# A change to a kernel

A Trainium2 kernel in Tile. Each change is traced through the code before it is run; then its result is given, and at the end why.

## The inputs

From the reference program:

~~~python
D_MODEL = 1024
BATCH = 1
SEQ = 1024
DEPTH = 1
CTX_LEN = 256
GRID_W = 64
EPS = 1e-6
SSD_EXPAND = 2
D_INNER = SSD_EXPAND * D_MODEL
HEAD_DIM = 64
N_HEADS = D_INNER // HEAD_DIM
N_GROUPS = 8
HEADS_PER_GROUP = N_HEADS // N_GROUPS
D_STATE = 128
D_CONV = 5
CHUNK = 128
DT_MIN = 1e-3
DT_MAX = 1e-1
GS = N_GROUPS * D_STATE
CONV_DIM = D_INNER + 2 * GS
FFT_WIDTH = D_MODEL
FFT_GROUPS = 8
FFT_GROUP_DIM = FFT_WIDTH // FFT_GROUPS
N_BRANCH = 2
DT_START = CONV_DIM
Z_START = DT_START + 2 * N_HEADS
FFT_START = Z_START + D_INNER
GATE_START = FFT_START + FFT_WIDTH
IN_WIDTH = GATE_START + N_BRANCH * D_MODEL
SSD_IN_WIDTH = Z_START
D_FF = 256 * ((8 * D_MODEL + 3 * 256 - 1) // (3 * 256))
kernel_name = 'hybrid_ssd_fourier_dit_block'
_first_inputs = setup_inputs
_narrow_inputs = setup_inputs
~~~

The reference program's inputs, by name, type and shape:

~~~text
x: float32 [1, 1024, 1024]
c: float32 [1, 1024]
ctx: float32 [1, 256, 1024]
c_ctx: float32 [1024]
w_ada: float32 [1, 1024, 6144]
b_ada: float32 [1, 6144]
norm1_g: float32 [1, 1024]
w_in: float32 [1, 1024, 9280]
conv_w: float32 [1, 5, 4096]
conv_b: float32 [1, 4096]
dt_bias: float32 [1, 2, 32]
a_log: float32 [1, 2, 32]
d_skip: float32 [1, 32]
ssd_norm_g: float32 [1, 2048]
w_ssd_out: float32 [1, 2048, 1024]
w_fft_out: float32 [1, 1024, 1024]
w_o: float32 [1, 1024, 1024]
norm2_g: float32 [1, 1024]
w_ffn_in: float32 [1, 1024, 5632]
w_ffn_out: float32 [1, 2816, 1024]
final_g: float32 [1024]
~~~

## The kernel

This version passes the check below. Parts that the changes do not touch are left out, as marked.

~~~python
import math
from contextlib import ExitStack
import numpy as np
import concourse.bass as bass
import concourse.tile as tile
from concourse import mybir
F32 = mybir.dt.float32
F32R = mybir.dt.float32r
AF = mybir.ActivationFunctionType
ALU = mybir.AluOpType
PSUM = bass.MemoryType.PSUM
P = 128
D = 1024
KT = D // P
L = 1024
LC = 256
NT = L // P
NTA = (L + LC) // P
NG = 8
HPG = 4
HD = 64
NFF = 22
EPS = 1e-6
V_C, V_CC, V_N1, V_N2, V_BA, V_CW, V_CB, V_SG = 0, 8, 16, 24, 32, 80, 240, 272
NV = 288
def half_cols():
    cols = []
    for i in range(8):
        if i == 0:
            cols.append([0, 1, 2, 3, 32, 63, 62, 61])
        else:
            cols.append([4 * i + q for q in range(4)] + [64 - 4 * i - q for q in range(4)])
    return cols
def tables():
# ... lines 35 to 50 left out
    def stage_c(blk, sign):
# ... lines 52 to 56 left out
        for j, (r, c) in enumerate(outs):
            ci, cn = blk.index(c), blk.index((-c) % 64)
            for q in range(16):
                if sign > 0:
                    t[q * 8 + ci, j] += cas16[neg[r], q]
                    t[q * 8 + cn, j] += cas16[r, q]
                else:
                    t[q * 8 + cn, j] += cas16[neg[r], q]
                    t[q * 8 + ci, j] -= cas16[r, q]
# ... lines 66 to 120 left out
def build(nc, tc, h, o, hook=None, stop=None):
    es = ExitStack()
    with es:
        _build(nc, tc, h, o, hook, stop, es)
def _build(nc, tc, h, o, hook, stop, es):
    def scratch(name, shape):
        t = tc.dram_tile(list(shape), F32, name=name)
        if hook is not None:
            hook(name, t)
        return t
    def pool(name, side="left", bufs=1, space=None):
        kw = {} if space is None else dict(space=space)
        return tc.tile_pool(name=name, bufs=bufs, side=side, reuse_waits="tile", **kw)
    s_x = [scratch(f"s_x{g}", [P, 2, NTA, P]) for g in range(NG)]
# ... lines 135 to 145 left out
    misc = const.tile([P, 6, P], F32, name="misc")
    nc.sync.dma_start(out=misc, in_=h["t_misc"].rearrange("p (a b) -> p a b", b=P))
    ident, tri_f, tri_b, e127, e0, ones = [misc[:, i, :] for i in range(6)]
    vecs = const.tile([P, NV], F32, name="vecs")
    nc.sync.dma_start(out=vecs, in_=h["vecs"])
    nhalf = const.tile([P, 16], F32, name="nhalf")
    nc.vector.memset(nhalf, -0.5)
    onec = const.tile([P, 1], F32, name="onec")
    nc.vector.memset(onec, 1.0 / D)
    ada = const.tile([P, 16, 2], F32, name="ada")
    sc1 = const.tile([P, 2, KT], F32, name="sc1")
    sv = const.tile([P, 2, KT], F32, name="sv")
    svt = const.tile([P, 2 * KT], F32, name="svt")
    ada2 = const.tile([P, 16], F32, name="ada2")
    sc2 = const.tile([P, 8], F32, name="sc2")
    wstack = ExitStack()
    wp = wstack.enter_context(pool("wp", "left"))
    NRAW, NHL = 2, 3
    def wload(src, cols=1024):
        raw = wp.tile([P, 1024], F32, name="wraw", bufs=NRAW)
        nc.sync.dma_start(out=raw[:, :cols], in_=src)
        return wsplit(raw, cols)
    def wsplit(raw, cols=1024):
        hi = wp.tile([P, 1024], F32R, name="whi", bufs=NHL)
        lo = wp.tile([P, 1024], F32R, name="wlo", bufs=NHL)
        nc.scalar.copy(out=hi[:, :cols], in_=raw[:, :cols])
        nc.gpsimd.tensor_tensor(out=lo[:, :cols], in0=raw[:, :cols], in1=hi[:, :cols].bitcast(F32), op=ALU.subtract)
        return hi, lo
    def mm3(ps, a, b, start, stop):
        nc.tensor.matmul(ps, lhsT=a[0], rhs=b[0], start=start, stop=False)
        nc.tensor.matmul(ps, lhsT=a[0], rhs=b[1], start=False, stop=False)
        nc.tensor.matmul(ps, lhsT=a[1], rhs=b[0], start=False, stop=stop)
    def mm3m(dsts, a, start, stop):
        for i, j in ((0, 0), (0, 1), (1, 0)):
            for ps, b in dsts:
                nc.tensor.matmul(ps, lhsT=a[i], rhs=b[j], start=start and (i, j) == (0, 0),
                                 stop=stop and (i, j) == (1, 0))
    right = ExitStack()
    hpool = right.enter_context(pool("hpool", "right"))
    h_hi = [hpool.tile([P, L], F32R, name=f"hhi{k}") for k in range(KT)]
    h_lo = [hpool.tile([P, L], F32R, name=f"hlo{k}") for k in range(KT)]
    dpool = right.enter_context(pool("dpool", "right"))
    dt_all = dpool.tile([P, NTA, 64], F32, name="dt_all")
    a_all = dpool.tile([P, NTA, 64], F32, name="a_all")
    wst_all = dpool.tile([P, NTA, 64], F32, name="wst_all")
    ea_all = dpool.tile([P, NT, 64], F32, name="ea_all")
    decp = dpool.tile([P, 9, 2, 32], F32, name="decp")
    rows = dpool.tile([P, 160], F32, name="rows")
# ... lines 194 to 196 left out
    hc_hi = [hcpool.tile([P, LC], F32R, name=f"hchi{k}") for k in range(KT)]
    hc_lo = [hcpool.tile([P, LC], F32R, name=f"hclo{k}") for k in range(KT)]
    ppm = phA.enter_context(pool("ppm", "left", space=PSUM))
    def in_ps():
        return ppm.tile([P, 512], F32, name="mm", bufs=3)
    def in_k(pss, w, k, ctx):
        sl = slice(k * P, k * P + P)
        dst = [(pss[0], (h_hi[k][:, 0:512], h_lo[k][:, 0:512])), (pss[1], (h_hi[k][:, 512:], h_lo[k][:, 512:]))]
        if ctx:
            dst.append((pss[2][:, :LC], (hc_hi[k], hc_lo[k])))
        mm3m(dst, (w[0][:, sl], w[1][:, sl]), k == 0, k == KT - 1)
    with pool("p0", "right") as p0, pool("pp0", "left", space=PSUM) as pp0:
        nc.vector.tensor_scalar(out=svt, in0=vecs[:, 0:16], scalar1=0.5, scalar2=None, op0=ALU.mult)
        th = p0.tile([P, 16], F32, name="th")
        nc.scalar.activation(out=th, in_=svt, func=AF.Tanh)
        nc.vector.scalar_tensor_tensor(out=sv.rearrange("p a b -> p (a b)"), in0=th, scalar=1.0, in1=svt,
                                       op0=ALU.add, op1=ALU.mult)
        xt = [p0.tile([P, L], F32, name=f"xt{k}") for k in range(KT)]
        ct = p0.tile([P, KT, LC], F32, name="ct")
        wa = {}
        def ada_load(hf, k):
            w = wa[(hf, k)] = p0.tile([P, 2, 512], F32, name="wa", bufs=5)
            nc.sync.dma_start(out=w, in_=h["wada1"][hf, k].rearrange("p (a b) -> p a b", a=2))
        def ada_k(hf, k):
            if (hf, k) not in wa:
                ada_load(hf, k)
            w = wa.pop((hf, k))
            for s in range(2):
                nc.tensor.matmul(gv[hf][s][:2, :], lhsT=sv[:, :, k], rhs=w[:, s, :], start=(k == 0), stop=(k == KT - 1))
        ada_load(0, 0)
        nc.sync.dma_start(out=ct, in_=h["cT"])
        ada_load(0, 1)
        for k in range(KT):
            nc.sync.dma_start(out=xt[k], in_=h["xT"][k])
            if k % 2 and k < 6:
                ada_load(0, 2 + k // 2)
        def sumsq(src, n, name):
            acc = p0.tile([P, n], F32, name=name)
            for k in range(KT):
                sq = acc if k == 0 else p0.tile([P, L], F32, name="sq", bufs=2)[:, :n]
                nc.scalar.activation(out=sq, in_=src(k), func=AF.Square)
                if k:
                    nc.vector.tensor_tensor(out=acc, in0=acc, in1=sq, op=ALU.add)
            return acc
        def rstd(sqacc, nt):
            cps = pp0.tile([P, 512], F32, name="cps", tag="cps", bufs=1)
            for t in range(nt):
                nc.tensor.matmul(cps[:, t:t + 1], lhsT=sqacc[:, t * P:(t + 1) * P], rhs=onec, start=True, stop=True)
            ms = p0.tile([P, 16], F32, name="ms", bufs=2)
            nc.vector.tensor_scalar(out=ms[:, :nt], in0=cps[:, :nt], scalar1=EPS, scalar2=None, op0=ALU.add)
            rs = p0.tile([P, 16], F32, name="rs", bufs=2)
            nc.gpsimd.tensor_tensor(out=rs[:, :nt], in0=ms[:, :nt], in1=nhalf[:, :nt], op=ALU.pow)
            return rs
        def rstd_bcast(rs, t0, nt):
            dg = p0.tile([P, L], F32, name="sq", bufs=2)[:, :512].rearrange("p (a b) -> p a b", b=P)
            for t in range(nt):
                nc.vector.tensor_scalar(out=dg[:, t, :], in0=ident, scalar1=rs[:, t0 + t:t0 + t + 1], scalar2=None, op0=ALU.mult)
            bc = in_ps()
            nc.tensor.matmul(bc[:, :nt * P], lhsT=ones, rhs=dg[:, :nt, :], start=True, stop=True)
            return bc
        def ada_end(hf):
            gr = p0.tile([2, 2, 512], F32, name="gr", bufs=1)
            tp = pp0.tile([P, 512], F32, name="gtr", tag="cps", bufs=1)
            for s in (1, 0):
                nc.scalar.copy(out=gr[:, s, :], in_=gv[hf][1 - s][:2, :])
            for s in (1, 0):
                for q in range(4):
                    nc.tensor.transpose(tp[:, (4 * s + q) * 2:(4 * s + q) * 2 + 2], gr[:, s, q * P:q * P + P], ident[:2, :2])
            for s in (1, 0):
                c0 = 8 * s + 4 * hf
                nc.vector.tensor_tensor(out=ada[:, c0:c0 + 4, :], in0=tp[:, 8 * s:8 * s + 8].rearrange("p (a b) -> p a b", b=2),
                                        in1=vecs[:, V_BA + c0:V_BA + c0 + 4, None].to_broadcast([P, 4, 2]), op=ALU.add)
            ks = slice(4 * hf, 4 * hf + 4)
            nc.vector.scalar_tensor_tensor(out=sc1[:, :, ks], in0=ada[:, 8 + 4 * hf:12 + 4 * hf, :].rearrange("p k b -> p b k"), scalar=1.0,
                                           in1=vecs[:, None, V_N1 + 4 * hf:V_N1 + 4 * hf + 4].to_broadcast([P, 2, 4]),
                                           op0=ALU.add, op1=ALU.mult)
        def normed(k):
            for hf in range(2):
                sl = slice(512 * hf, 512 * hf + 512)
                nc.vector.tensor_tensor(out=xt[k][:, sl], in0=xt[k][:, sl], in1=bcs[hf], op=ALU.mult)
        def modulated(k):
            nc.vector.tensor_scalar(out=xt[k], in0=xt[k], scalar1=sc1[:, 0, k:k + 1], scalar2=ada[:, k, 0:1],
                                    op0=ALU.mult, op1=ALU.add)
            nc.scalar.copy(out=h_hi[k], in_=xt[k])
            nc.vector.tensor_tensor(out=h_lo[k], in0=xt[k], in1=h_hi[k].bitcast(F32), op=ALU.subtract)
            cm = ct[:, k, :]
            nc.vector.tensor_scalar(out=cm, in0=cm, scalar1=sc1[:, 1, k:k + 1], scalar2=ada[:, k, 1:2],
                                    op0=ALU.mult, op1=ALU.add)
            nc.scalar.copy(out=hc_hi[k], in_=cm)
            nc.gpsimd.tensor_tensor(out=hc_lo[k], in0=cm, in1=hc_hi[k].bitcast(F32), op=ALU.subtract)
        gv = [[pp0.tile([P, 512], F32, name="gv", bufs=4) for _ in range(2)] for _ in range(2)]
        with tc.manual_schedule(engines={mybir.EngineType.PE}):
            ada_k(0, 0)
            csq = sumsq(lambda k: ct[:, k, :], LC, "csq")
            rsc = rstd(csq, 2)
            ada_k(0, 1)
            ada_k(0, 2)
            bcc = rstd_bcast(rsc, 0, 2)
            sqacc = sumsq(lambda k: xt[k], L, "sqacc")
            for k in range(KT):
                nc.vector.tensor_tensor(out=ct[:, k, :], in0=ct[:, k, :], in1=bcc[:, :LC], op=ALU.mult)
            for k in range(3, 6):
                ada_k(0, k)
            rs = rstd(sqacc, NT)
            for k in range(6, 8):
                ada_k(0, k)
            bcs = [rstd_bcast(rs, t0, 4) for t0 in (0, 4)]
            for k in range(4):
                normed(k)
            ada_k(1, 0)
            ada_end(0)
            ada_k(1, 1)
            for k in range(4):
                modulated(k)
            for k in range(2, 5):
                ada_k(1, k)
            for k in range(4, KT):
                normed(k)
            w0 = wload(h["wxbc"][0])
            for k in range(5, 8):
                ada_k(1, k)
            pss0 = [in_ps() for _ in range(3)]
            in_k(pss0, w0, 0, True)
            ada_end(1)
            for k in range(4, KT):
                modulated(k)
            for k in range(1, KT):
                in_k(pss0, w0, k, True)
    if hook is not None:
        hook("h_hi", h_hi)
        hook("h_lo", h_lo)
        hook("hc_hi", hc_hi)
        hook("hc_lo", hc_lo)
    if stop == "0":
        phA.close(); right.close()
        wstack.close()
        return
    pa = phA.enter_context(pool("pa", "right"))
    ppa = phA.enter_context(pool("ppa", "left", space=PSUM))
    NPAD = 2
    pads = [pa.tile([P, 1286], F32, name=f"pad{i}") for i in range(NPAD)]
    for pd in pads:
        nc.vector.memset(pd[:, 0:2], 0.0)
        nc.vector.memset(pd[:, 1026:1028], 0.0)
        nc.vector.memset(pd[:, 1284:1286], 0.0)
    cwh = pa.tile([P, 192], F32, name="cwh")
    nc.vector.tensor_scalar(out=cwh, in0=vecs[:, V_CW:V_CW + 192], scalar1=0.5, scalar2=None, op0=ALU.mult)
    cst = {}
    csl = {}
    for nm in ("tr", "mm"):
        ppa.tile([P, 512], F32, name=nm, bufs=2 if nm == "tr" else 3)
    nmm = [0]
    def a_ps(n):
        nmm[0] += 1
        return [ppa.tile([P, 512], F32, name="mm", bufs=3) if nmm[0] % 2 else in_ps() for _ in range(n)]
    def a_transposes(b, part):
        kind = "x" if b < 16 else "b"
        if part == 0:
            cst[b] = pa.tile([P, NTA, P], F32, name="cst", bufs=2)
        q0, nq = ((0, 4), (4, 4), (8, 2))[part]
        tp = ppa.tile([P, 4, P], F32, name="tr", bufs=2)
        for q in range(nq):
            c0 = (q0 + q) * P if q0 < 8 else 1026 + q * P
            nc.tensor.transpose(tp[:, q, :], csl[b][:, c0:c0 + P], ident)
        nc.scalar.copy(out=cst[b][:, q0:q0 + nq, :], in_=tp[:, :nq, :])
        if part == 2:
            nc.sync.dma_start(out=s_x[b // 2][:, b % 2] if kind == "x" else s_bt[b - 16], in_=cst.pop(b))
    def phase_a_block(b):
        kind = "x" if b < 16 else ("b" if b < 24 else "c")
        n = 1024 if kind == "c" else 1282
        if b == 0:
            pss = pss0
        else:
            w = wload(h["wxbc"][b])
            pss = a_ps(2 if kind == "c" else 3)
            for k in range(KT):
                in_k(pss, w, k, kind != "c")
                if k in (1, 3, 5) and 0 <= b - 2 < 24:
                    a_transposes(b - 2, k // 2)
        pd = pads[b % NPAD]
        nc.scalar.copy(out=pd[:, 2:514], in_=pss[0])
        nc.scalar.copy(out=pd[:, 514:1026], in_=pss[1])
        if kind != "c":
            nc.scalar.copy(out=pd[:, 1028:1284], in_=pss[2][:, :LC])
        v = pa.tile([P, 1282], F32, name="cv", bufs=2)
        nc.vector.tensor_scalar(out=v[:, :n], in0=pd[:, 0:n], scalar1=cwh[:, 5 * b:5 * b + 1],
# ... lines 383 to 386 left out
        s_ = pa.tile([P, 1282], F32, name="csl", bufs=3)
        csl[b] = s_
        nc.scalar.activation(out=s_[:, :n], in_=v[:, :n], func=AF.Tanh)
        nc.vector.scalar_tensor_tensor(out=s_[:, :n], in0=s_[:, :n], scalar=1.0, in1=v[:, :n], op0=ALU.add, op1=ALU.mult)
        if kind == "c":
# ... lines 392 to 395 left out
    def ada_step(i):
        piece, k = i // KT, i % KT
        if k == 0:
            ada_acc[0] = pa.tile([P, 1024], F32, name="aacc", bufs=1)
        acc = ada_acc[0]
        w = pa.tile([P, 1024], F32, name="wa2", bufs=2)
        nc.sync.dma_start(out=w, in_=h["wada2"][piece, k])
        if k == 0:
            nc.vector.tensor_scalar(out=acc, in0=w, scalar1=sv[:, 0, 0:1], scalar2=None, op0=ALU.mult)
        else:
            nc.vector.scalar_tensor_tensor(out=acc, in0=w, scalar=sv[:, 0, k:k + 1], in1=acc, op0=ALU.mult, op1=ALU.add)
        if k == KT - 1:
            if piece in (0, 3):
                for q in range(2):
                    row = pa.tile([1, 512], F32, name="grow", bufs=1)
                    cps = ppa.tile([P, 512], F32, name="tr", bufs=2)
                    nc.tensor.matmul(cps[:1, :], lhsT=ones[:, 0:1], rhs=acc[:, 512 * q:512 * q + 512], start=True, stop=True)
                    nc.scalar.copy(out=row, in_=cps[:1, :])
                    nc.sync.dma_start(out=s_g[piece // 3][:, 512 * q:512 * q + 512], in_=row)
            else:
                cps = ppa.tile([P, 512], F32, name="tr", bufs=2)
# ... lines 417 to 420 left out
    def phase_dt():
        raw = pa.tile([P, 512], F32, name="wdraw")
        nc.sync.dma_start(out=raw, in_=h["wdt"])
        whi = pa.tile([P, KT, 64], F32R, name="wdhi")
        wlo = pa.tile([P, KT, 64], F32R, name="wdlo")
        rawv = raw.rearrange("p (a b) -> p a b", b=64)
        nc.scalar.copy(out=whi, in_=rawv)
        nc.gpsimd.tensor_tensor(out=wlo, in0=rawv, in1=whi.bitcast(F32), op=ALU.subtract)
        pss = a_ps(3)
        for k in range(KT):
            mm3m([(pss[0][:64], (h_hi[k][:, 0:512], h_lo[k][:, 0:512])),
                  (pss[1][:64], (h_hi[k][:, 512:], h_lo[k][:, 512:])),
                  (pss[2][:64, :LC], (hc_hi[k], hc_lo[k]))], (whi[:, k, :], wlo[:, k, :]), k == 0, k == KT - 1)
        dT = pa.tile([64, 1282], F32, name="dT", tag="cv", bufs=2)
        nc.scalar.copy(out=dT[:, 0:512], in_=pss[0][:64])
        nc.scalar.copy(out=dT[:, 512:1024], in_=pss[1][:64])
        nc.scalar.copy(out=dT[:, 1024:1280], in_=pss[2][:64, :LC])
        u = pa.tile([P, NTA, 64], F32, name="du")
        for q0 in (0, 5):
            tp = ppa.tile([P, 512], F32, name="tr", bufs=2)
# ... lines 441 to 445 left out
        N = NTA * 64
        T = [pa.tile([P, N], F32, name=f"dt{i}") for i in range(4)]
        e, r, pq, acc = T
        nc.vector.scalar_tensor_tensor(out=e, in0=uf, scalar=-1.0, in1=uf, op0=ALU.mult, op1=ALU.min)
        nc.scalar.activation(out=e, in_=e, func=AF.Exp)
        nc.vector.tensor_scalar(out=r, in0=e, scalar1=2.0, scalar2=None, op0=ALU.add)
        nc.vector.reciprocal(out=r, in_=r)
# ... lines 453 to 461 left out
        ae = pa.tile([P, 64], F32, name="ae")
        nc.scalar.activation(out=ae, in_=rows[:, 64:128], func=AF.Exp)
        da = e.rearrange("p (a b) -> p a b", b=64)
        nc.vector.scalar_tensor_tensor(out=da, in0=dt_all, scalar=-1.0, in1=ae[:, None, :].to_broadcast([P, NTA, 64]),
                                       op0=ALU.mult, op1=ALU.mult)
        for d, tri in ((0, tri_f), (1, tri_b)):
            ps = ppa.tile([P, 512], F32, name="tr", bufs=2)
            nc.tensor.matmul(ps[:, :320], lhsT=tri, rhs=da[:, :, 32 * d:32 * d + 32], start=True, stop=True)
            nc.scalar.copy(out=a_all[:, :, 32 * d:32 * d + 32], in_=ps[:, :320].rearrange("p (a b) -> p a b", b=32))
        ex = acc.rearrange("p (a b) -> p a b", b=64)
        for d, sel in ((0, e127), (1, e0)):
            ps = ppa.tile([P, 512], F32, name="tr", bufs=2)
            nc.tensor.matmul(ps[:, :320], lhsT=sel, rhs=a_all[:, :, 32 * d:32 * d + 32], start=True, stop=True)
            psv = ps[:, :320].rearrange("p (a b) -> p a b", b=32)
            nc.vector.tensor_tensor(out=ex[:, :, 32 * d:32 * d + 32], in0=psv, in1=a_all[:, :, 32 * d:32 * d + 32], op=ALU.subtract)
            order = [8, 9, 0, 1, 2, 3, 4, 5, 6] if d == 0 else [9, 8, 7, 6, 5, 4, 3, 2, 1]
            for i, c_ in enumerate(order):
                nc.scalar.activation(out=decp[:, i, d, :], in_=psv[:, c_, :], func=AF.Exp)
        nc.scalar.activation(out=ex, in_=ex, func=AF.Exp)
        nc.vector.tensor_tensor(out=wst_all, in0=dt_all, in1=ex, op=ALU.mult)
        nc.scalar.activation(out=ea_all, in_=a_all[:, :NT, :], func=AF.Exp)
        ar = pa.tile([64, NT, P], F32, name="ar", tag="cst", bufs=2)
        for q0 in (0, 4):
            tp = ppa.tile([P, 4, P], F32, name="tr", bufs=2)
            for q in range(4):
                nc.tensor.transpose(tp[:64, q, :], a_all[:, q0 + q, :], ident)
            nc.scalar.copy(out=ar[:, q0:q0 + 4, :], in_=tp[:64])
        for d in range(2):
            for g in range(NG):
# ... lines 491 to 508 left out
    for nm, shape, bufs in (("bh", [P, 2, P], 4), ("xwf", [P, 256], 2), ("xwb", [P, 256], 2), ("ust", [P, 256], 2), ("gt", [P, 512], 2)):
        pb.tile(shape, F32, name=nm, bufs=bufs)
    def fill_ps():
        return ppb.tile([P, 512], F32, name="fill", bufs=3)
    zs_of = {}
    def tm_units(wi):
        w = [wload(h["wzf"][wi, kh]) for kh in range(2)]
        for t in range(NT):
            ps = fill_ps()[:, :256]
            for k in range(KT):
                hi, lo = w[k // 4]
                wsl = slice((k % 4) * 256, (k % 4) * 256 + 256)
                tsl = slice(t * P, t * P + P)
                mm3(ps, (h_hi[k][:, tsl], h_lo[k][:, tsl]), (hi[:, wsl], lo[:, wsl]), k == 0, k == KT - 1)
            if wi < NG:
                z = pb.tile([P, 256], F32, name="zs", bufs=11)
                nc.scalar.activation(out=z, in_=ps, func=AF.Tanh, scale=0.5)
                nc.vector.scalar_tensor_tensor(out=z, in0=z, scalar=1.0, in1=ps, op0=ALU.add, op1=ALU.mult)
                zs_of[(wi, t)] = z
            else:
                u = pb.tile([P, 256], F32, name="ust", bufs=2)
                nc.scalar.copy(out=u, in_=ps)
                nc.sync.dma_start(out=s_u[wi - NG][:, t, :], in_=u)
            yield
    def gate_units(j):
        hi, lo = wload(h["wgate"][j])
        pss = [fill_ps() for _ in range(2)]
        for k in range(KT):
            sl = slice(k * P, k * P + P)
            mm3m([(pss[0], (h_hi[k][:, 0:512], h_lo[k][:, 0:512])), (pss[1], (h_hi[k][:, 512:], h_lo[k][:, 512:]))],
                 (hi[:, sl], lo[:, sl]), k == 0, k == KT - 1)
            if k == KT - 1:
                for hf in range(2):
                    gt = pb.tile([P, 512], F32, name="gt", bufs=2)
                    nc.scalar.activation(out=gt, in_=pss[hf], func=AF.Tanh, scale=0.5)
                    nc.sync.dma_start(out=s_gate[j][:, 512 * hf:512 * hf + 512], in_=gt)
            if k % 2 == 1:
# ... lines 546 to 552 left out
    class Group:
        def __init__(self, g):
            self.g = g
            self.hs = slice(4 * g, 4 * g + 4)
            self.xh, self.bh = [None] * 5, [None] * 5
            self.bT, self.cT = [None] * 4, [None] * 4
            self.Sf, self.Sb = [], []
            self.yz = [None] * NT
            self.st = {}
        def load_states(self):
            for q in (4, 0, 3, 1, 2):
                t = pb.tile([P, 2, 2, P], F32, name="xh", bufs=8)
                nc.sync.dma_start(out=t, in_=s_x[self.g][:, :, 2 * q:2 * q + 2, :])
                self.xh[q] = t
                t = pb.tile([P, 2, P], F32, name="bh", bufs=4)
                nc.sync.dma_start(out=t, in_=s_bt[self.g][:, 2 * q:2 * q + 2, :])
                self.bh[q] = t
        def load_bc(self, q):
            self.bT[q] = pb.tile([P, 256], F32, name="bT", bufs=2)
            nc.sync.dma_start(out=self.bT[q], in_=s_bT[self.g][:, 256 * q:256 * q + 256])
            self.cT[q] = pb.tile([P, 256], F32, name="cT", bufs=2)
            nc.sync.dma_start(out=self.cT[q], in_=s_cT[self.g][:, 256 * q:256 * q + 256])
        def X(self, c):
            return self.xh[c // 2][:, :, c % 2, :].rearrange("p a (j e) -> p a j e", e=HD)
        def Xj(self, c, j):
            return self.xh[c // 2][:, j // 2, c % 2, (j % 2) * HD:(j % 2) * HD + HD]
        def Bt(self, c):
            return self.bh[c // 2][:, c % 2, :]
        def state_a(self, i):
            g, cf, cb = self.g, orf[i], orb[i]
            xf = pb.tile([P, 256], F32, name="xwf", bufs=2)
            xb = pb.tile([P, 256], F32, name="xwb", bufs=2)
            nc.vector.tensor_tensor(out=v4(xf), in0=self.X(cf), in1=bc4(wst_all[:, cf, self.hs]), op=ALU.mult)
            nc.gpsimd.tensor_tensor(out=v4(xb), in0=self.X(cb), in1=bc4(wst_all[:, cb, 32 + 4 * g:36 + 4 * g]), op=ALU.mult)
            self.st[i] = (xf, xb)
        def state_b(self, i):
            cf, cb = orf[i], orb[i]
            xf, xb = self.st.pop(i)
            st = ppb.tile([P, 512], F32, name="st", bufs=1)
            nc.tensor.matmul(st[:, 0:256], lhsT=self.Bt(cf), rhs=xf, start=True, stop=True)
            nc.tensor.matmul(st[:, 256:512], lhsT=self.Bt(cb), rhs=xb, start=True, stop=True)
            for d, S in ((0, self.Sf), (1, self.Sb)):
                sn = pb.tile([P, 256], F32, name=f"S{d}", bufs=9)
                sv_ = st[:, 256 * d:256 * d + 256]
                if i == 0:
                    nc.scalar.copy(out=sn, in_=sv_)
                else:
                    nc.gpsimd.tensor_tensor(out=vj(sn), in0=vj(S[-1]), in1=bcj(decp[:, i, d, self.hs]), op=ALU.mult)
                    nc.vector.tensor_tensor(out=sn, in0=sn, in1=sv_, op=ALU.add)
                S.append(sn)
        def y_load(self, c):
            if c % 2 == 0:
                self.load_bc(c // 2)
            abc = pb.tile([P, 2, HPG, P], F32, name="abc", bufs=2)
            nc.sync.dma_start(out=abc.rearrange("p a b c -> p (a b c)"),
                              in_=s_a[self.g, c].rearrange("d j l -> (d j l)")[None, :].broadcast_to([P, 1024]))
            self.abc = abc
        def y_a(self, c):
            g, abc = self.g, self.abc
            csl = slice((c % 2) * P, (c % 2) * P + P)
            cb = ppb.tile([P, 512], F32, name="cb", bufs=1)[:, :P]
            nc.tensor.matmul(cb, lhsT=self.bT[c // 2][:, csl], rhs=self.cT[c // 2][:, csl], start=True, stop=True)
            yo = ppb.tile([P, 512], F32, name="yo", bufs=1)
            nc.tensor.matmul(yo[:, 0:256], lhsT=self.cT[c // 2][:, csl], rhs=self.Sf[1 + c], start=True, stop=True)
            nc.tensor.matmul(yo[:, 256:512], lhsT=self.cT[c // 2][:, csl], rhs=self.Sb[8 - c], start=True, stop=True)
            cbl = pb.tile([P, P], F32, name="cbl", bufs=2)
            cbu = pb.tile([P, P], F32, name="cbu", bufs=2)
            nc.vector.tensor_tensor(out=cbu, in0=cb, in1=tri_b, op=ALU.mult)
            nc.vector.tensor_tensor(out=cbl, in0=cb, in1=tri_f, op=ALU.mult)
            G = pb.tile([P, HPG, P], F32, name="G", bufs=2)
            E = abc[:, 0]
            for j in range(HPG):
                hf_, hb_ = 4 * g + j, 32 + 4 * g + j
                nc.vector.tensor_scalar(out=E[:, j, :], in0=abc[:, 0, j, :], scalar1=a_all[:, c, hf_:hf_ + 1], scalar2=None,
                                        op0=ALU.subtract)
                nc.vector.scalar_tensor_tensor(out=E[:, j, :], in0=abc[:, 1, j, :], scalar=a_all[:, c, hb_:hb_ + 1],
                                               in1=E[:, j, :], op0=ALU.subtract, op1=ALU.min)
            nc.scalar.activation(out=E, in_=E, func=AF.Exp)
            for j in range(HPG):
                hf_, hb_ = 4 * g + j, 32 + 4 * g + j
                nc.scalar.activation(out=G[:, j, :], in_=cbu, func=AF.Copy, scale=dt_all[:, c, hb_:hb_ + 1])
                nc.vector.scalar_tensor_tensor(out=G[:, j, :], in0=cbl, scalar=dt_all[:, c, hf_:hf_ + 1], in1=G[:, j, :],
                                               op0=ALU.mult, op1=ALU.add)
            nc.vector.tensor_tensor(out=G, in0=E, in1=G, op=ALU.mult)
            self.G = G
            y2 = pb.tile([P, 2, HPG, HD], F32, name="y2", bufs=2)
# ... lines 639 to 641 left out
            xd = pb.tile([P, 256], F32, name="xd", bufs=2)
# ... lines 643 to 647 left out
        def y_b(self, c):
            G, xd = self.G, self.xd
            yd = ppb.tile([P, 512], F32, name="yd", bufs=1)[:, :256]
            for j in range(HPG):
                nc.tensor.matmul(yd[:, j * HD:j * HD + HD], lhsT=G[:, j, :], rhs=self.Xj(c, j), start=True, stop=True)
            if c % 2 == 0:
                self.ssq = pb.tile([P, 2], F32, name="ssq", bufs=3)
            yc = pb.tile([P, 256], F32, name="yz", bufs=4)
            nc.vector.tensor_tensor(out=yc, in0=xd, in1=yd, op=ALU.add)
            nc.vector.tensor_tensor(out=yc, in0=yc, in1=zs_of.pop((self.g, c)), op=ALU.mult)
            nc.scalar.activation(out=xd, in_=yc, func=AF.Square, accum_out=self.ssq[:, c % 2:c % 2 + 1])
            self.yz[c] = yc
            if c % 2 == 1:
                ssq = self.ssq
                nc.vector.tensor_scalar(out=ssq, in0=ssq, scalar1=1.0 / 256, scalar2=4 * EPS, op0=ALU.mult, op1=ALU.add)
                rs = pb.tile([P, 2], F32, name="grs", bufs=3)
# ... lines 664 to 666 left out
        def y_c(self, c):
            if c % 2 == 0:
                self.yst = pb.tile([P, 2, 2, P], F32, name="yst", bufs=1)
            tp = ppb.tile([P, 512], F32, name="ytr", bufs=1)
            for hh in range(2):
                nc.tensor.transpose(tp[:, hh * P:hh * P + P], self.yz[c][:, hh * P:hh * P + P], ident)
            for hh in range(2):
                gi = V_SG + 2 * self.g + hh
                nc.scalar.activation(out=self.yst[:, hh, c % 2, :], in_=tp[:, hh * P:hh * P + P], func=AF.Copy,
                                     scale=vecs[:, gi:gi + 1])
            self.yz[c] = None
            if c % 2 == 1:
# ... lines 679 to 681 left out
    def fill_stream():
        yield from tm_units(0)
        jg = 0
        for g in range(NG - 1):
            for _ in range((3, 2, 3, 2, 3, 1, 2)[g]):
                yield from gate_units(jg)
                jg += 1
            if g in (1, 3, 5, 6):
                yield from tm_units(NG + (1, 3, 5, 6).index(g))
            yield from tm_units(g + 1)
    fill = fill_stream()
    nfill = [0]
    def run_fill(n):
        while nfill[0] < n:
            nfill[0] += 1
            try:
                next(fill)
            except StopIteration:
                return
# ... lines 701 to 709 left out
    LAG = 4
    nticks = NG * NT
    groups[0].y_load(0)
    for n in range(nticks + LAG + 1):
# ... lines 714 to 723 left out
        if n < nticks:
# ... lines 725 to 727 left out
            if g + 1 < NG:
                for i in ((c,) if c < 7 else (7, 8)):
                    if i + 1 < 9:
                        groups[g + 1].state_a(i + 1)
# ... lines 732 to 745 left out
    tf = pq.tile([P, 544], F32, name="tf")
    ph, pl = [None] * 8, [None] * 8
    for i in (0, 4, 1, 5, 2, 6, 3, 7):
        ph[i] = pq.tile([P, 16, 33], F32R, name=f"ph{i}")
        pl[i] = pq.tile([P, 16, 33], F32R, name=f"pl{i}")
    xh64 = pq.tile([8, 16, 33], F32R, name="xh64")
    xl64 = pq.tile([8, 16, 33], F32R, name="xl64")
# ... lines 753 to 755 left out
    with pool("pc", "right") as pc, pool("ppc", "left", space=PSUM) as ppc:
        c64 = pc.tile([P, 8, 8], F32, name="c64")
        def stage_c_evac(b0, b1, hi, lo, np_):
            hv = [(hi[:, :, 32], lo[:, :, 32], b0[:np_, 0:16]),
                  (hi[:, :, 0:16].rearrange("p r (i n) -> p r i n", n=4), lo[:, :, 0:16].rearrange("p r (i n) -> p r i n", n=4),
                   b0[:np_, 16:272].rearrange("p (i r n) -> p r i n", r=16, n=4)),
                  (hi[:, :, 16:32].rearrange("p r (i n) -> p r i n", n=4), lo[:, :, 16:32].rearrange("p r (i n) -> p r i n", n=4),
                   b1[:np_, 0:256].rearrange("p (i r n) -> p r i n", r=16, n=4))]
            for a, b, src in hv:
                nc.scalar.copy(out=a, in_=src)
                nc.vector.tensor_tensor(out=b, in0=src, in1=a.bitcast(F32), op=ALU.subtract)
        def stage_c(lhs, kind, np_):
            b0 = ppc.tile([P, 512], F32, name="sc", bufs=4)
            b1 = ppc.tile([P, 512], F32, name="sc", bufs=4)
            nc.tensor.matmul(b0[:np_, 0:80], lhsT=lhs(0), rhs=t_c[kind][0], start=True, stop=True)
            for i in range(1, 8):
                dst = b0[:np_, 16 + 64 * i:80 + 64 * i] if i < 4 else b1[:np_, 64 * (i - 4):64 * (i - 4) + 64]
                nc.tensor.matmul(dst, lhsT=lhs(i), rhs=t_c[kind][1], start=True, stop=True)
            return b0, b1
        for pr in range(4):
            U = pc.tile([P, NT, 256], F32, name="U", bufs=2)
            nc.sync.dma_start(out=U, in_=s_u[pr])
            bt = pc.tile([P, 8, 2, 2, 64], F32, name="bt", bufs=2)
            for gg in range(2):
                at = pc.tile([P, 8, 16, 8], F32, name="at", bufs=2)
                for hf in range(2):
                    ps = ppc.tile([P, 512], F32, name="sab", bufs=4)
# ... lines 783 to 785 left out
                    if hf == 0:
                        nc.scalar.copy(out=at[:, :, 0:8, :], in_=psv)
                    else:
                        nc.vector.tensor_copy(out=at[:, :, 8:16, :], in_=psv)
                for hf in range(2):
                    ps = ppc.tile([P, 512], F32, name="sab", bufs=4)
# ... lines 792 to 795 left out
                    if hf == 0:
                        nc.scalar.copy(out=bt[:, 0:4, :, gg, :], in_=psv)
                    else:
                        nc.vector.tensor_copy(out=bt[:, 4:8, :, gg, :], in_=psv)
            nc.vector.tensor_copy(out=c64[:, :, 2 * pr:2 * pr + 2], in_=bt[:, :, 1, :, 0])
# ... lines 801 to 806 left out
    def mtile(dt=F32):
        return mp.tile([P, 512], dt, name="m", tag="m", bufs=34)
    m1 = [[None, None] for _ in range(KT)]
    with pool("pc2", "right") as pc, pool("ppc2", "left", space=PSUM) as ppc:
        f64 = pc.tile([8, L], F32, name="f64", tag="wfa", bufs=2)
        f64h = pc.tile([8, L], F32R, name="f64h")
        f64l = pc.tile([8, L], F32R, name="f64l")
        nc.sync.dma_start(out=f64, in_=h["wf64"])
        nc.vector.tensor_scalar(out=f64, in0=f64, scalar1=2.0, scalar2=None, op0=ALU.mult)
        nc.vector.tensor_copy(out=f64h, in_=f64)
        nc.vector.tensor_tensor(out=f64l, in0=f64, in1=f64h.bitcast(F32), op=ALU.subtract)
        for jd in range(8):
            ra = pc.tile([P, 1024], F32, name="wfa", bufs=2)
            rb = pc.tile([P, 1024], F32, name="wfb", bufs=2)
# ... lines 821 to 823 left out
            nc.vector.tensor_tensor(out=wraw[:, :512], in0=ra[:, :512], in1=rb[:, :512], op=ALU.add)
            nc.vector.tensor_tensor(out=wraw[:, 512:], in0=ra[:, 512:], in1=rb[:, 512:], op=ALU.subtract)
            hi, lo = wsplit(wraw)
            sp = [ppc.tile([P, 512], F32, name="spq", bufs=7) for _ in range(2)]
            sq = [ppc.tile([P, 512], F32, name="spq", bufs=7) for _ in range(2)]
            rh = lambda t, hf: t[:, 8 * hf:8 * hf + 8, :].rearrange("p a b -> p (a b)")
            for i in range(4):
                sl = slice(i * P, i * P + P)
                mm3m([(sp[hf][:, :264], (rh(ph[i], hf), rh(pl[i], hf))) for hf in range(2)], (hi[:, sl], lo[:, sl]), i == 0, False)
            sl = slice(jd * P, jd * P + P)
            mm3m([(sp[hf][:, :264], (rh(xh64, hf), rh(xl64, hf))) for hf in range(2)], (f64h[:, sl], f64l[:, sl]), False, True)
            for i in range(4):
                sl = slice(512 + i * P, 512 + i * P + P)
                mm3m([(sq[hf][:, :264], (rh(ph[4 + i], hf), rh(pl[4 + i], hf))) for hf in range(2)], (hi[:, sl], lo[:, sl]), i == 0, i == 3)
            sqs = pc.tile([P, 16, 33], F32, name="sqs", bufs=2)
            f = pc.tile([P, 16, 64], F32, name="f", bufs=2)
            spv = []
            for hf in range(2):
                nc.scalar.copy(out=sqs[:, 8 * hf:8 * hf + 8, :], in_=sq[hf][:, :264].rearrange("p (r c) -> p r c", c=33))
                spv.append(sp[hf][:, :264].rearrange("p (r c) -> p r c", c=33))
                nc.vector.tensor_tensor(out=f[:, 8 * hf:8 * hf + 8, 0:33], in0=spv[hf], in1=sqs[:, 8 * hf:8 * hf + 8, :], op=ALU.add)
            nc.vector.tensor_tensor(out=f[:, 0, 63:32:-1], in0=spv[0][:, 0, 1:32], in1=sqs[:, 0, 1:32], op=ALU.subtract)
            nc.vector.tensor_tensor(out=f[:, 15:8:-1, 63:32:-1], in0=spv[0][:, 1:8, 1:32], in1=sqs[:, 1:8, 1:32], op=ALU.subtract)
            nc.vector.tensor_tensor(out=f[:, 8:0:-1, 63:32:-1], in0=spv[1][:, :, 1:32], in1=sqs[:, 8:16, 1:32], op=ALU.subtract)
            gt = pc.tile([P, L], F32, name="gt1", bufs=2)
            nc.sync.dma_start(out=gt, in_=s_gate[8 + jd])
            ff = f.rearrange("p r c -> p (r c)")
            for hf in range(2):
                hs = slice(512 * hf, 512 * hf + 512)
                m1[jd][hf] = mtile()
                nc.vector.scalar_tensor_tensor(out=m1[jd][hf], in0=gt[:, hs], scalar=1.0, in1=ff[:, hs], op0=ALU.add, op1=ALU.mult)
# ... lines 855 to 864 left out
    with pool("pd", "left") as pd_, pool("ppd", "left", space=PSUM) as ppd:
        for kh in range(2):
            if kh == 0:
                pd_.tile([P, L], F32R, name="ylo", bufs=8)
                pd_.tile([P, L], F32, name="gt0", bufs=2)
            ys = []
            for k in range(8):
                raw = pd_.tile([P, L], F32, name="yraw", bufs=2)
                nc.sync.dma_start(out=raw, in_=s_y[8 * kh + k])
                if kh == 0 and k < 2:
                    hi = pd_.tile([P, L], F32R, name=f"yh{k}")
                    lo = pd_.tile([P, L], F32R, name=f"yl{k}")
                else:
                    hi = pd_.tile([P, L], F32R, name="yhi", bufs=8)
                    lo = pd_.tile([P, L], F32R, name="ylo", bufs=8)
                nc.scalar.copy(out=hi, in_=raw)
                nc.vector.tensor_tensor(out=lo, in0=raw, in1=hi.bitcast(F32), op=ALU.subtract)
                ys.append((hi, lo))
            for jd in range(8):
                hi, lo = wload(h["wssd"][jd, kh])
                pss = [ppd.tile([P, 512], F32, name="dm", bufs=6) for _ in range(2)]
                for k in range(8):
                    sl = slice(k * P, k * P + P)
                    mm3m([(pss[hf], (ys[k][0][:, 512 * hf:512 * hf + 512], ys[k][1][:, 512 * hf:512 * hf + 512])) for hf in range(2)],
                         (hi[:, sl], lo[:, sl]), k == 0, k == 7)
                gt = pd_.tile([P, L], F32, name="gt0", bufs=2)
                nc.sync.dma_start(out=gt, in_=s_gate[jd])
                for hf in range(2):
# ... lines 893 to 895 left out
                    if kh == 1:
                        a, b = mtile(F32R), mtile(F32R)
                        nc.scalar.copy(out=a, in_=m1[jd][hf])
                        nc.vector.tensor_tensor(out=b, in0=m1[jd][hf], in1=a.bitcast(F32), op=ALU.subtract)
                        mg[jd][hf] = (a, b)
    if hook is not None:
# ... lines 902 to 906 left out
    def bcast_row(pl_, name, j, scale):
        t = pl_.tile([P, D], F32, name=name)
        nc.sync.dma_start(out=t, in_=h["grow"][j:j + 1, :].broadcast_to([P, D]))
        if j < 2:
            u = pl_.tile([P, D], F32, name=name + "r")
            nc.sync.dma_start(out=u, in_=s_g[j].broadcast_to([P, D]))
            nc.vector.tensor_tensor(out=t, in0=t, in1=u, op=ALU.add)
        if scale != 1.0:
            nc.vector.tensor_scalar(out=t, in0=t, scalar1=scale, scalar2=None, op0=ALU.mult)
        return t
    rE = ExitStack()
    hp = rE.enter_context(pool("hp", "right"))
    h2 = [hp.tile([P, KT, 512], F32, name=f"h2{hf}") for hf in range(2)]
    opB11, opB21 = [None] * 4, [None] * 4
    def msplit(src, e=0):
        a, b = mtile(F32R), mtile(F32R)
        nc.scalar.copy(out=a, in_=src)
        (nc.gpsimd if e else nc.vector).tensor_tensor(out=b, in0=src, in1=a.bitcast(F32), op=ALU.subtract)
        return a, b
    with pool("pe", "left") as pe, pool("ppe", "left", space=PSUM) as ppe:
        g1bc = bcast_row(pe, "g1bc", 0, 0.5)
        ssq = pe.tile([P, NT, 2], F32, name="essq")
        xx = {}
        for dh in range(2):
            ds_ = slice(512 * dh, 512 * dh + 512)
            wo = []
            for k in range(KT):
                raw = pe.tile([P, 512], F32, name="wor", bufs=2)
                nc.sync.dma_start(out=raw, in_=h["wo"][k][:, ds_])
                hi = pe.tile([P, 512], F32R, name="woh", bufs=10)
                lo = pe.tile([P, 512], F32R, name="wol", bufs=10)
                nc.scalar.copy(out=hi, in_=raw)
                nc.gpsimd.tensor_tensor(out=lo, in0=raw, in1=hi.bitcast(F32), op=ALU.subtract)
                wo.append((hi, lo))
            for t in range(NT):
                hf, tt = t // 4, t % 4
                ts_ = slice(tt * P, tt * P + P)
                ps = ppe.tile([P, 512], F32, name="em", bufs=4)
                for k in range(KT):
                    mm3(ps, (mg[k][hf][0][:, ts_], mg[k][hf][1][:, ts_]), wo[k], k == 0, k == KT - 1)
                xr = pe.tile([P, 512], F32, name="xr", bufs=2)
                nc.sync.dma_start(out=xr, in_=h["xN"][t][:, ds_])
                x_ = pe.tile([P, 512], F32, name=f"xx{dh}", bufs=8 if dh == 0 else 2)
                nc.vector.tensor_tensor(out=x_, in0=ps, in1=g1bc[:, ds_], op=ALU.mult)
                nc.vector.tensor_tensor(out=x_, in0=x_, in1=xr, op=ALU.add)
                nc.sync.dma_start(out=s_xn[t][:, ds_], in_=x_)
                nc.scalar.activation(out=xr, in_=x_, func=AF.Square, accum_out=ssq[:, t, dh:dh + 1])
                xx[(t, dh)] = x_
                if dh == 0:
                    continue
                ms = pe.tile([P, 2], F32, name="ems", bufs=2)
# ... lines 958 to 960 left out
                for q in range(2):
                    nc.vector.tensor_scalar(out=xx[(t, q)], in0=xx[(t, q)], scalar1=ms[:, 1:2], scalar2=None, op0=ALU.mult)
                    tp = ppe.tile([P, 4, P], F32, name="etr", bufs=4)
                    for i in range(4):
                        nc.tensor.transpose(tp[:, i, :], xx[(t, q)][:, i * P:i * P + P], ident)
                    for i in range(4):
                        k = 4 * q + i
                        if i % 2:
                            nc.scalar.activation(out=h2[hf][:, k, ts_], in_=tp[:, i, :], func=AF.Identity,
                                                 scale=sc2[:, k:k + 1], bias=sh2[:, k:k + 1])
                        else:
                            nc.vector.tensor_scalar(out=h2[hf][:, k, ts_], in0=tp[:, i, :], scalar1=sc2[:, k:k + 1],
                                                    scalar2=sh2[:, k:k + 1], op0=ALU.mult, op1=ALU.add)
# ... lines 974 to 980 left out
    def tsplit(src, e=0):
        a = mp2.tile([P, 512], F32R, name="m2", tag="m2", bufs=24)
        b = mp2.tile([P, 512], F32R, name="m2", tag="m2", bufs=24)
        nc.scalar.copy(out=a, in_=src)
        (nc.gpsimd if e else nc.vector).tensor_tensor(out=b, in0=src, in1=a.bitcast(F32), op=ALU.subtract)
        return a, b
    opB22, opT1, opT2, opT3, opT4 = [[None] * 4 for _ in range(5)]
# ... lines 988 to 992 left out
    for i in range(4):
        b11, b21, b12, b22 = qd(i)
        tt3[i] = fa.tile([P, 512], F32, name="wt", bufs=5)
        nc.vector.tensor_tensor(out=tt3[i], in0=b22, in1=b12, op=ALU.subtract)
        opT3[i] = tsplit(tt3[i], i % 2)
    for i in range(4):
        b11, b21, b12, b22 = qd(i)
        nc.vector.tensor_tensor(out=b12, in0=b12, in1=b11, op=ALU.subtract)
        opT1[i] = tsplit(b12, i % 2)
    for i in range(4):
        b11, b21, b12, b22 = qd(i)
        nc.vector.tensor_tensor(out=b22, in0=b22, in1=b12, op=ALU.subtract)
        opT2[i] = tsplit(b22, i % 2)
    for i in range(4):
        b11, b21, b12, b22 = qd(i)
        nc.vector.tensor_tensor(out=b21, in0=b21, in1=b22, op=ALU.subtract)
        opT4[i] = msplit(b21, i % 2)
    rE.close()
    def opsplit(src, e):
        a = fa.tile([P, 512], F32R, name="oph", bufs=8)
        b = fa.tile([P, 512], F32R, name="opl", bufs=8)
        nc.scalar.copy(out=a, in_=src)
        (nc.gpsimd if e else nc.vector).tensor_tensor(out=b, in0=src, in1=a.bitcast(F32), op=ALU.subtract)
        return a, b
    def product(ps, a, b):
        for i in range(4):
            sl = slice(i * P, i * P + P)
            mm3(ps, (a[0][:, sl], a[1][:, sl]), b[i], i == 0, i == 3)
    with pool("fb", "right") as fb, pool("ppf", "left", space=PSUM) as ppf:
        def ft():
            return fb.tile([P, 512], F32, name="fe", bufs=8)
        for j in range(NFF):
            rg = fa.tile([P, 1024], F32, name="fraw", bufs=3)
            nc.sync.dma_start(out=rg, in_=h["wfi"][j])
            ru = fa.tile([P, 1024], F32, name="fraw", bufs=3)
            nc.sync.dma_start(out=ru, in_=h["wfi"][NFF + j])
            a11, a12, a21, a22 = rg[:, :512], rg[:, 512:], ru[:, :512], ru[:, 512:]
            w1, w2, w3, w4 = [fa.tile([P, 512], F32, name="wt", bufs=5) for _ in range(4)]
            p1, p2, p3, p4, p5, p6, p7 = [ppf.tile([P, 512], F32, name="fp", bufs=8) for _ in range(7)]
# ... lines 1032 to 1060 left out
    with pool("pg", "right") as pg, pool("ppg", "left", space=PSUM) as ppg:
# ... lines 1062 to 1064 left out
        def g_ops(hf, k):
            raw = fa.tile([P, 1024], F32, name="fraw", bufs=3)
            nc.sync.dma_start(out=raw, in_=h["wfo"][k])
            sr = fa.tile([P, 512], F32, name="wt", bufs=5)
            nc.sync.dma_start(out=sr, in_=s_s[k][:, 512 * hf:512 * hf + 512])
            return msplit(sr), [opsplit(raw[:, 512 * d:512 * d + 512], 1) for d in range(2)]
        for hf in range(2):
            acc = [[ppg.tile([P, 512], F32, name="gm", bufs=8) for _ in range(2)] for _ in range(4)]
            def g_mm(t, k, op):
                (a, b), w = op
                sl = slice(t * P, t * P + P)
                for d in range(2):
                    mm3(acc[t][d], (a[:, sl], b[:, sl]), w[d], k == 0, k == NFF - 1)
            NL = 3
# ... lines 1079 to 1083 left out
            for t in range(4):
# ... lines 1085 to 1087 left out
                xx = pg.tile([P, D], F32, name="gx", bufs=2)
                nc.sync.dma_start(out=xx, in_=s_xn[tg])
                yy = pg.tile([P, D], F32, name="gy", bufs=2)
                ssq = pg.tile([P, 4], F32, name="gssq", bufs=2)
# ... lines 1092 to 1104 left out
def kernel(**inputs):
    import concourse.bacc as bacc
    from concourse.bass_utils import run_bass_kernel_spmd
    arrays = layout(**{k: np.asarray(v) for k, v in inputs.items()})
    nc = bacc.Bacc("TRN2", target_bir_lowering=False, num_devices=1)
    h = {k: nc.dram_tensor(f"in_{k}", v.shape, mybir.dt.from_np(v.dtype), kind="ExternalInput").ap() for k, v in arrays.items()}
    o = nc.dram_tensor("out_y", (NT, P, D), F32, kind="ExternalOutput").ap()
    with tile.TileContext(nc, schedule_with_timeline_sim=True) as tc:
        build(nc, tc, h, o)
    r = run_bass_kernel_spmd(nc, [{f"in_{k}": v for k, v in arrays.items()}], core_ids=[0])
    y = np.asarray(r.results[0]["out_y"])
    return y.reshape(1, L, D)
~~~

## The check

Each version is built for the chip and then run in the instruction-level simulator with its race detector on. The run must end, and the outputs must be finite and agree with the reference within bounds. A version can fail by a data race, a semaphore race, a deadlock, NaN or inf, wrong values, a read of memory that it has not written, or a refusal by the build. The simulator fills memory that was never written with NaN and refuses most reads of bytes that still belong to an earlier tile. Tile gives a tile its slot at its first write; tiles of one tag take their slots in the order in which the code first writes them, while other ready work may be reordered; a deadlock over slots is found when the kernel is built.

## Change 1, to the kernel above

~~~diff
--- before.py
+++ after.py
@@ -275,13 +275,19 @@
                 sl = slice(512 * hf, 512 * hf + 512)
                 nc.vector.tensor_tensor(out=xt[k][:, sl], in0=xt[k][:, sl], in1=bcs[hf], op=ALU.mult)
         def modulated(k):
-            nc.vector.tensor_scalar(out=xt[k], in0=xt[k], scalar1=sc1[:, 0, k:k + 1], scalar2=ada[:, k, 0:1],
-                                    op0=ALU.mult, op1=ALU.add)
-            nc.scalar.copy(out=h_hi[k], in_=xt[k])
-            nc.vector.tensor_tensor(out=h_lo[k], in0=xt[k], in1=h_hi[k].bitcast(F32), op=ALU.subtract)
+            sc, sh = sc1[:, 0, k:k + 1], ada[:, k, 0:1]
+            if k < 4:
+                nc.vector.tensor_scalar(out=xt[k], in0=xt[k], scalar1=sc, scalar2=sh, op0=ALU.mult, op1=ALU.add)
+                nc.scalar.copy(out=h_hi[k], in_=xt[k])
+                nc.vector.tensor_tensor(out=h_lo[k], in0=xt[k], in1=h_hi[k].bitcast(F32), op=ALU.subtract)
+            else:
+                for hf in range(2):
+                    sl = slice(512 * hf, 512 * hf + 512)
+                    nc.vector.scalar_tensor_tensor(out=xt[k][:, sl], in0=xt[k][:, sl], scalar=sc, in1=bcs[hf], op0=ALU.mult, op1=ALU.mult)
+                nc.scalar.activation(out=h_hi[k], in_=xt[k], func=AF.Identity, bias=sh)
+                nc.vector.scalar_tensor_tensor(out=h_lo[k], in0=xt[k], scalar=sh, in1=h_hi[k].bitcast(F32), op0=ALU.add, op1=ALU.subtract)
             cm = ct[:, k, :]
-            nc.vector.tensor_scalar(out=cm, in0=cm, scalar1=sc1[:, 1, k:k + 1], scalar2=ada[:, k, 1:2],
-                                    op0=ALU.mult, op1=ALU.add)
+            nc.scalar.activation(out=cm, in_=cm, func=AF.Identity, scale=sc1[:, 1, k:k + 1], bias=ada[:, k, 1:2])
             nc.scalar.copy(out=hc_hi[k], in_=cm)
             nc.gpsimd.tensor_tensor(out=hc_lo[k], in0=cm, in1=hc_hi[k].bitcast(F32), op=ALU.subtract)
         gv = [[pp0.tile([P, 512], F32, name="gv", bufs=4) for _ in range(2)] for _ in range(2)]
@@ -310,8 +316,6 @@
                 modulated(k)
             for k in range(2, 5):
                 ada_k(1, k)
-            for k in range(4, KT):
-                normed(k)
             w0 = wload(h["wxbc"][0])
             for k in range(5, 8):
                 ada_k(1, k)
~~~

### Trace

1. Hunks in order.
 - Hunk 1a, `modulated(k)` for `k < 4`: the same three instructions, with `sc`, `sh` naming `sc1[:, 0, k:k + 1]` and `ada[:, k, 0:1]`. Touches `xt[k]`, `h_hi[k]`, `h_lo[k]`.
 - Hunk 1b, `k >= 4`: two VectorE instructions per k read `xt[k]` halves, `sc` and PSUM tiles `bcs[0]`, `bcs[1]` (pool `ppm`, tag `mm`, `bufs=3`). ScalarE writes `h_hi[k]` with bias `sh`; VectorE writes `h_lo[k]`.
 - Hunk 1c: the context affine `cm` moves from VectorE to ScalarE, with scale and bias as [P, 1] columns.
 - Hunk 2: `normed(k)` for k = 4..7 is removed. It stood before `w0 = wload(...)`, and was the last reader of `bcs`.

2. Hunk 1a. Is any operand changed? `sc` and `sh` are the same slices, with the same ops in the same order. For k = 0..3 `normed(k)` is still called earlier, so `xt[k]` is scaled by `bcs` once. `sc1` columns 0..3 come from `ada_end(0)`, called before. Nothing differs.

3. Hunk 1b, arithmetic. Formerly x·r, then ·sc + sh. Now (x·sc)·r is left in `xt[k]`, `h_hi` is Identity of that plus `sh`, and `h_lo` is (`xt[k]` + `sh`) − `h_hi`. With k = 4, `sc = sc1[:, 0, 4:5]` and `sh = ada[:, 4, 0:1]`; with k = 7, columns 7. `ada_end(1)` writes `ada[:, 4:8]` and `ada[:, 12:16]` (c0 = 4 and 12) and `sc1[:, :, 4:8]`. The hi plus lo sum is the same quantity up to rounding. The value question closes at the `op0=ALU.add, op1=ALU.subtract` line.

4. Hunk 1b, legality. Each new VectorE instruction has one SBUF tensor (`xt[k][:, sl]`), one PSUM tensor (`bcs[hf]`) and a pointer scalar in SBUF. The Trainium skill's PSUM page allows at most one tensor input from PSUM to a VectorE instruction and does not count pointer scalars. Shapes are [P, 512] on all three. `bcs[hf]` is the whole `bc` tile of 512 columns, written by `rstd_bcast` with nt = 4, so 4·128 = 512 columns are filled. The read is legal and of written bytes.

5. Hunk 1c, legality and order. ScalarE computes func(scale·in + bias), with [128, 1] operands allowed. `cm` is SBUF, written in place at the same addresses. The next ScalarE copy reads `cm`, a same-engine read after write; the semaphores for this are generated from the tile access history. `sc1[:, 1, k]` and `ada[:, k, 1]` are written by the `ada_end` of the half concerned. AF.Identity with pointer scale and bias is already used in the `h2` evacuation. No fault.

6. Hunk 2: who releases the `bcs` slots now? Count tag `mm` in `ppm`, three slots. First writes in code order:
 - `bcc = rstd_bcast(rsc, 0, 2)`: slot 0.
 - `bcs[0]`: slot 1.
 - `bcs[1]`: slot 2.
 - `pss0 = [in_ps() for _ in range(3)]`: three more tiles, first written inside `in_k(pss0, w0, 0, True)`.
 A slot is freed only after all accessors of its tile. `bcc` has its last reader in the loop multiplying `ct[:, k, :]`, well before. So one slot is free for `pss0[0]`; `pss0[1]` and `pss0[2]` need the slots of `bcs[0]` and `bcs[1]`.

7. Could a spare bank serve them? `bufs=3` caps the tag. The banks in this phase are 3 for `mm`, 4 for `gv` and 1 for `cps`, which is 8, all that PSUM has. `ppa`'s own `mm` tag is a different pool and opens later. So two `pss0` tiles must wait for `bcs`.

8. Who last reads `bcs`? Before the change: `normed(0..7)`, all ahead of `in_k(pss0, w0, 0, True)` in the code, depending only on `xt` and on the PE broadcast, which were already issued. After the change: `normed(0..3)`, then `modulated(4..7)`. The instruction for k = 4 is `scalar=sc` with `sc = sc1[:, 0, 4:5]`. That column is written only by `ada_end(1)`, at `out=sc1[:, :, ks]` with ks = slice(4, 8).

9. What does `ada_end(1)` need? Its `sc1` line reads `ada[:, 12:16, :]`; that is added from `tp`, which is written by `nc.tensor.transpose(tp[:, ...], gr[:, s, ...], ident[:2, :2])`, eight transposes on PE. `gr` comes from `gv[1]`, finished by `ada_k(1, 7)`. So the last `bcs` readers depend on PE transposes of `ada_end(1)`.

10. Where do those transposes stand on PE? The region is `with tc.manual_schedule(engines={mybir.EngineType.PE})`, so the PE stream is taken in code order: `ada_k(1, 5..7)`, then `in_k(pss0, w0, 0, True)`, then `ada_end(1)`'s transposes, then `in_k(pss0, w0, k, True)` for k = 1..7. The code order is explicit:
 `in_k(pss0, w0, 0, True)` / `ada_end(1)` / `modulated(k)` for k = 4..7.

11. Run it by hand. `mm3m` in `in_k`, k = 0, i,j = (0, 0): the first matmul writes `pss0[0]` (slot 0, free). The second writes `pss0[1]`, first write, needing slot 1, held by `bcs[0]`. `bcs[0]` is released after the hf = 0 instruction of `modulated(7)`. That waits for `sc1[:, 0, 7]`, which waits for the `ada_end(1)` transposes, which stand behind this very matmul in PE's order. The third matmul, `pss0[2]`, likewise waits for `bcs[1]`. The chain closes on itself: matmul into `pss0[1]` → release of `bcs[0]` → `modulated(4..7)` → `sc1[:, :, 4:8]` → transposes → after the matmul.

12. Can reordering break the cycle? VectorE may be reordered, but each of its `bcs` readers for k ≥ 4 needs `sc1` columns 4..7. ScalarE cannot help. PE is the engine whose order is fixed by hand, and MATMULs start and complete in program order. The slot choice between the `pss0` tiles does not matter either: two of three must take `bcs` slots whichever is first. Nothing closes the suspicion, and it follows on every schedule that keeps the written PE order.

13. Remaining places. `w0 = wload(...)` uses `wp` tags that `bcs` does not touch. `ada_k(1, ...)` needs `wa` tiles, bufs=5, unaffected. The new access to `bcs` stays inside the pools that own it (`ppm` outlives `p0`). No added tile, so there is no space growth.

14. Weighing. The arithmetic, operand rules and written-bytes questions close in steps 2 to 5. The lifetime of `bcs`, extended past the first write of `pss0` with three slots for five live tiles, does not. It is a wait cycle between a slot and the PE order, and a slot deadlock is found when the kernel is built, before any value is compared. The forecast is a deadlock over the `mm` slots of `ppm`, reported at the build; the only doubt is whether the manual PE order is as strict as its name and the interleaved code suggest.

Verdict before the run: it deadlocks (chance of passing: 4 in 100).

### Result

The version deadlocked.

~~~text
DeadlockException: Deadlock detected!
Tile whi_1025 (needed by I-1027, InstTensorCopy from kernel.py::171) is waiting for a slot of tag 'whi' (without tag= or offset=, a tile's tag is its name) of pool 'wp' (bufs=3); all of that tag's slots are held by whi_457, whi_630, whi_911.
Tile wraw_1251 (needed by I-1252, InstDMACopy from kernel.py::166) is waiting for a slot of tag 'wraw' (without tag= or offset=, a tile's tag is its name) of pool 'wp' (bufs=2); all of that tag's slots are held by wraw_1023, wraw_1137.
Tile mm_474 (needed by I-477, InstMatmult from kernel.py::181) is waiting for a slot of tag 'mm' (without tag= or offset=, a tile's tag is its name) of pool 'ppm' (bufs=3); all of that tag's slots are held by mm_379, mm_386, mm_473.
If the tiles on a line above must be live at the same time, raise bufs= for their tag or give some of them another tag.
  line 1116, in kernel: with tile.TileContext(nc, schedule_with_timeline_sim=True) as tc:
~~~

## Trying a fix

Step 11 found it: mm_474 is pss0[1], needed by matmul I-477; mm_379 and mm_386 are bcs[0] and bcs[1], mm_473 is pss0[0]. The whi and wraw lines are later weight loads queued behind. The transposes of ada_end(1) must precede that matmul on PE.

~~~diff
--- before.py
+++ after.py
@@ -320,10 +320,9 @@
             for k in range(5, 8):
                 ada_k(1, k)
-            pss0 = [in_ps() for _ in range(3)]
-            in_k(pss0, w0, 0, True)
             ada_end(1)
             for k in range(4, KT):
                 modulated(k)
-            for k in range(1, KT):
+            pss0 = [in_ps() for _ in range(3)]
+            for k in range(KT):
                 in_k(pss0, w0, k, True)
     if hook is not None:
~~~

With ada_end(1) ahead of in_k(pss0, w0, 0, True), its transposes wait only for gv[1] and the cps slot that ada_end(0) frees. Then sc1 columns 4 to 7 are written, modulated(4..7) reads bcs for the last time, and two mm slots come free. No tile is added and the accumulation order of pss0 is unchanged. The remaining risk is a fault in the fused arithmetic or its synchronisation that the deadlock hid; the operand checks leave that small. Chance of passing: 92 in 100.

The patched version passed the check.

The run confirms the cause and that moving `ada_end(1)` and `modulated(4..7)` ahead cures the fault; it did not test the move of `ada_end(1)` alone, and the patched version was not run on a chip. The first matmul into `pss0[0]` loses its early place. "must precede" is too strong: another tag for `bcs`, within eight banks, would also do. "wait only for" omits `gr`'s slot (`bufs=1`).

## Why change 1 failed

The build's slot rule decides it: when all of its tag's slots are held, a first write waits until one is released, and a release waits for every accessor of the tile. Under `manual_schedule` PE keeps the written order, so it cannot pass the waiting matmul to reach the transposes. Before the change, `normed(k)` for k = 4..7 read `bcs` without `sc1`, and that protected the lines.

On a chip. The build stops while the instructions are being ordered, so no program exists and nothing reaches a chip.

The trace in hindsight. Steps 6 to 12 decided it, and step 11 named the waiting tile and what holds its slots. Recounted: 3 + 4 + 1 = 8 banks, eight transposes, five tiles over three slots; all hold. One sentence is false: step 4 says that each new VectorE instruction has one PSUM tensor and [P, 512] operands, but the new `h_lo` instruction reads two SBUF tensors of 1024 columns, `xt[k]` and `h_hi[k]`, and no PSUM. It stands in the patched version, so the verdict does not turn on it. The doubt in step 14, whether the manual PE order is strict, is settled by the deadlock and by the pass once that order was changed. The new arithmetic and ScalarE operands, closed in steps 3 to 5, stand unchanged in the patched version. No step rested on left-out lines.

To carry over. When a change moves the last reader of a tile later, list what that reader now depends on, and check that none of it stands, in a hand-fixed engine order, behind the first write of a tile that must wait for the slot which that reader holds.
